# A change to a kernel

A Trainium2 kernel in Tile for eight cores. Each change is traced through the code before it is run; then its result is given, and at the end why.

## The inputs

From the reference program:

~~~python
D_MODEL = 2048
BATCH = 1
SEQ = 512
DEPTH = 1
GRID_W = 64
ROPE_THETA = 10000.0
RMS_EPS = 1e-6
Q_BLOCK = 128
N_HEADS_A = 8
N_KV_A = 2
HEAD_DIM_A = 128
GROUPS_A = N_HEADS_A // N_KV_A
N_HEADS_B = 8
Q_LORA = 512
KV_LORA = 512
NOPE_DIM_B = 128
ROPE_DIM_B = 64
V_DIM_B = 128
QK_DIM_B = NOPE_DIM_B + ROPE_DIM_B
D_FF = ((8 * D_MODEL // 3 + 255) // 256) * 256
PLE_DIM = 256
COL_SIZES = (
    N_HEADS_A * HEAD_DIM_A,
    N_KV_A * HEAD_DIM_A,
    N_KV_A * HEAD_DIM_A,
    Q_LORA,
    KV_LORA,
    ROPE_DIM_B,
    D_MODEL,
    D_MODEL,
)
IN_COLS = sum(COL_SIZES)
SPLITS = tuple(int(s) for s in np.cumsum(COL_SIZES)[:-1])
kernel_name = "hybrid_gqa_mla_gated_encoder_block"
_drawn_inputs = setup_float32
def setup_float32(seed: int = 0) -> dict:
    key = jax.random.key(0)
    ks = jax.random.split(key, 32)
    f32 = jnp.float32
    def w(k, shape, fan_in):
        return jax.random.normal(k, shape, f32) * (fan_in ** -0.5)
    def gain(k, n):
        return 1.0 + 0.02 * jax.random.normal(k, (DEPTH, n), f32)
    return {
        "x": jax.random.normal(ks[0], (BATCH, SEQ, D_MODEL), f32),
        "p": jax.random.normal(ks[1], (DEPTH, BATCH, SEQ, PLE_DIM), f32),
        "g_mix": gain(ks[2], D_MODEL),
        "w_in": w(ks[3], (DEPTH, D_MODEL, IN_COLS), D_MODEL),
        "q_norm_a": gain(ks[4], HEAD_DIM_A),
        "k_norm_a": gain(ks[5], HEAD_DIM_A),
        "q_a_norm": gain(ks[6], Q_LORA),
        "w_q_b": w(ks[7], (DEPTH, Q_LORA, N_HEADS_B * QK_DIM_B), Q_LORA),
        "kv_a_norm": gain(ks[8], KV_LORA),
        "w_kv_b": w(ks[9], (DEPTH, KV_LORA, N_HEADS_B * (NOPE_DIM_B + V_DIM_B)), KV_LORA),
        "w_a_out": w(ks[10], (DEPTH, N_HEADS_A * HEAD_DIM_A, D_MODEL), N_HEADS_A * HEAD_DIM_A),
        "w_b_out": w(ks[11], (DEPTH, N_HEADS_B * V_DIM_B, D_MODEL), N_HEADS_B * V_DIM_B),
        "w_o": w(ks[12], (DEPTH, D_MODEL, D_MODEL), D_MODEL),
        "g_ffn": gain(ks[13], D_MODEL),
        "w_gate_up": w(ks[14], (DEPTH, D_MODEL, 2 * D_FF), D_MODEL),
        "w_down": w(ks[15], (DEPTH, D_FF, D_MODEL), D_FF),
        "g_ple": gain(ks[16], D_MODEL),
        "w_ple_gate": w(ks[17], (DEPTH, D_MODEL, D_MODEL), D_MODEL),
        "w_ple_proj": w(ks[18], (DEPTH, PLE_DIM, D_MODEL), PLE_DIM),
        "g_ple_post": gain(ks[19], D_MODEL),
        "g_final": 1.0 + 0.02 * jax.random.normal(ks[20], (D_MODEL,), f32),
    }
def setup_float32(seed=0):
    import zlib
    import numpy as np
    out = dict(_drawn_inputs(seed))
    spreads = {}
    factors = {'g_mix': 8.0,
     'q_norm_a': 8.0,
     'k_norm_a': 8.0,
     'q_a_norm': 8.0,
     'kv_a_norm': 8.0,
     'g_ffn': 4.1,
     'g_ple': 64.0,
     'g_ple_post': 55.248,
     'g_final': 8.263}
    for name, (base, spread) in spreads.items():
        noise = np.random.default_rng([zlib.crc32(name.encode()), seed]).standard_normal(out[name].shape)
        drawn = base * np.exp(spread * noise) if base else spread * noise
        out[name] = __import__('jax').numpy.asarray(drawn.astype(out[name].dtype))
    for name, factor in factors.items():
        out[name] = (out[name] * factor).astype(out[name].dtype)
    return out
def setup_inputs():
    return {k: jnp.asarray(v).astype(jnp.bfloat16) for k, v in setup_float32(0).items()}
~~~

## The kernel

This version passes the check below.

~~~python
import numpy as np
import concourse.bass as bass
from concourse import mybir
from concourse.libnrt import PhysicalAddress, get_dma_mask_from_physical, logical_to_physical_core_id
F32 = mybir.dt.float32
BF = mybir.dt.bfloat16
F16 = mybir.dt.float16
FR = mybir.dt.float32r
ALU = mybir.AluOpType
ACT = mybir.ActivationFunctionType
AX = mybir.AxisListType
EPS = 1e-6
ALL = ("core_a", "core_b", "hbm")
def input_shard_spec():
    return {
        "w_q_b": (None, None, ALL),
        "w_kv_b": (None, None, ALL),
        "w_a_out": (None, None, ALL),
        "w_b_out": (None, None, ALL),
        "w_o": (None, None, ALL),
        "w_down": (None, None, ALL),
        "w_ple_gate": (None, None, ALL),
        "w_ple_proj": (None, None, ALL),
        "g_ffn": (None, ALL),
        "g_ple": (None, ALL),
        "g_ple_post": (None, ALL),
        "g_final": (ALL,),
    }
def rope_tables():
    row = np.repeat(np.arange(8, dtype=np.float32), 64)
    col = np.tile(np.arange(64, dtype=np.float32), 8)
    def cs(d):
        half = d // 2
        inv = (1.0 / (np.float32(10000.0) ** (np.arange(0, half, 2, dtype=np.float32) / half))).astype(np.float32)
        a = np.stack([row[:, None] * inv[None], col[:, None] * inv[None]], 1).astype(np.float32)
        return np.cos(a), np.sin(a)
    ca, sa = cs(128)
    cb, sn = cs(64)
    cbf = np.stack([cb, cb], 2).reshape(512, 64)
    sbf = np.stack([-sn, sn], 2).reshape(512, 64)
    t = np.concatenate([ca.reshape(512, 64), sa.reshape(512, 64), cbf, sbf], 1).astype(np.float32)
    return t.reshape(4, 128, 256).transpose(1, 0, 2).reshape(128, 1024).copy()
def kernel(tc, ins, outs):
    nc = tc.nc
    out = outs[0]
    G8 = [list(range(8))]
    V, A, T, P, SY = nc.vector, nc.scalar, nc.tensor, nc.gpsimd, nc.sync
    pid = nc.partition_id()
    rope_d = nc.inline_tensor(rope_tables(), name="rope_c")
    ET = mybir.EngineType
    sync_dep = lambda a, b, why: tc.add_manual_dep(
        a.ins, b.ins.name, mybir.DependencyInfo(mybir.DependencyClass.Sync, mybir.DependencyReason.DATA), reason=why
    )
    with (
        tc.sbuf_pool(name="main", bufs=1) as mp,
        tc.psum_pool(name="ps", bufs=8) as pp,
        tc.manual_schedule(engines={ET.PE, ET.Activation, ET.DVE, ET.Pool, ET.SP}),
    ):
        cnt = [0]
        wpool = [None]
        def sb(shape, dt, name, pool=None):
            return (pool or mp).tile(shape, dt, name=name)
        def wk(shape, dt, tag):
            cnt[0] += 1
            return wpool[0].tile(shape, dt, name=f"{tag}{cnt[0]}", tag=tag)
        def bank(shape, dt=F32):
            cnt[0] += 1
            return pp.tile(shape, dt, name=f"ps{cnt[0]}", tag="b")
        chain = []
        def load(dst, src, after=None, depth=2):
            i = SY.dma_start(dst, src)
            if len(chain) >= depth:
                sync_dep(i, chain[-depth], "load throttle")
            if after is not None:
                sync_dep(i, after, "load after exchange")
            chain.append(i)
            return i
        s1cm = tc.sbuf_pool(name="s1", bufs=1, side="right")
        s1 = s1cm.__enter__()
        w1cm = tc.sbuf_pool(name="w1", bufs=2, side="right")
        w1 = w1cm.__enter__()
        wpool[0] = w1
        s0cm = tc.sbuf_pool(name="s0", bufs=1)
        s0 = s0cm.__enter__()
        big = sb([128, 6 * 4096], F16, "big")
        off = [0]
        def carve(shape, dt):
            n = int(np.prod(shape[1:])) * mybir.dt.size(dt) // 2
            ap = big[:, off[0] : off[0] + n]
            off[0] += n
            assert off[0] <= 6 * 4096
            if dt != F16:
                ap = ap.bitcast(dt)
            return ap if len(shape) == 2 else ap.rearrange("p (a b) -> p a b", a=shape[1])
        wz = sb([128, 512], BF, "wz", s0)
        V.memset(wz[:], 0.0)
        actw = sb([128, 1], F32, "actw")
        xs = sb([128, 1024], BF, "xs", s0)
        xq = pid // 2
        xh = pid % 2
        identf = sb([128, 128], F32, "identf")
        grow = sb([16, 128], BF, "grow", s0)
        growl = sb([8, 128], BF, "growl", s0)
        rope = carve([128, 4, 256], F32)
        SY.dma_start(rope, rope_d[:, :].rearrange("p (t c) -> p t c", t=4))
        SY.dma_start(xs[:], ins["x"][0, bass.ds(xq * 128, 128), bass.ds(xh * 1024, 1024)])
        A.dma_start(grow[:], ins["g_mix"][0].rearrange("(a p) -> a p", p=128))
        A.dma_start(growl[0:4, :], ins["q_a_norm"][0].rearrange("(a p) -> a p", p=128))
        A.dma_start(growl[4:8, :], ins["kv_a_norm"][0].rearrange("(a p) -> a p", p=128))
        onesf = sb([128, 128], F32, "onesf")
        V.memset(onesf[:], 1.0)
        P.affine_select(identf[:], onesf[:], [[-1, 128]], ALU.is_equal, 0.0, base=0, channel_multiplier=1)
        A.activation(actw[:], wz[:, 0:1], ACT.Exp)
        gqk = sb([128, 2, 128], BF, "gqk", s1)
        warm = bank([128, 512])
        for _ in range(10):
            T.matmul(warm[:], wz[:, 0:128], wz[:], start=True, stop=True)
        win = ins["w_in"][0].rearrange("(k p) c -> p k c", p=128)
        wtq = sb([128, 16, 128], BF, "wtq", s0)
        wtk = sb([128, 16, 72], BF, "wtk", s0)
        wl = sb([128, 16, 128], BF, "wl", s0)
        wg = carve([128, 16, 512], BF)
        wgA = wg.rearrange("p (h k) c -> p h k c", h=2)
        winA = win.rearrange("p (h k) c -> p h k c", h=2)
        def load_wgA(q):
            return [(wgA[:, h, q * 4 : q * 4 + 4, 0:256], winA[:, h, q * 4 : q * 4 + 4, bass.ds(pid * 256 + 2624, 256)]) for h in range(2)]
        for d, src in load_wgA(0):
            SY.dma_start(d, src)
        wlA = wl[:].rearrange("p (h k) c -> p h k c", h=2)
        def load_wl(q):
            return [(wlA[:, h, q * 4 : q * 4 + 4, :], winA[:, h, q * 4 : q * 4 + 4, bass.ds(pid * 128 + 1536, 128)]) for h in range(2)]
        for d, src in load_wl(0):
            chain.append(SY.dma_start(d, src))
        xTp = [carve([128, 8, 256], F16) for _ in range(4)]
        xo = sb([128, 4, 256], BF, "xo")
        wq = sb([128, 4, 192], BF, "wq", s1)
        wkv = sb([128, 4, 256], BF, "wkv", s1)
        mhalf = sb([128, 16], F32, "mhalf")
        P.memset(mhalf[:], -0.5)
        grows = sb([128, 4, 256], BF, "grows")
        ringA = [sb([128, 4096], F16, f"ringA{h}") for h in range(2)]
        ringB = [sb([128, 4224], F16, "ringB0"), sb([128, 4608], F16, "ringB1")]
        rA = [ringA[q // 2][:, (q % 2) * 2048 : (q % 2) * 2048 + 2048].rearrange("p (s c) -> p s c", s=8) for q in range(4)]
        rB = [ringB[q // 2][:, (q % 2) * 2048 : (q % 2) * 2048 + 2048].rearrange("p (s c) -> p s c", s=8) for q in range(4)]
        lg = ringB[0][:].rearrange("p (s c) -> p s c", s=8)
        tmg = ringB[1][:].bitcast(F32).rearrange("p (s c) -> p s c", s=8)
        sst_shape = lambda i, q: (8, 2 if i == 2 else 1)
        sst = [[sb([128, *sst_shape(i, q)], F32, f"sst{i}{q}") for q in range(4)] for i in range(3)]
        sse_g = sb([128, 8, 4], F32, "sse_g")
        ssk_g = sb([128, 8, 4], F32, "ssk_g")
        actg = [[big[:, (h * 3 + g) * 4096 : (h * 3 + g + 1) * 4096].rearrange("p (s c) -> p s c", s=8) for g in range(3)] for h in range(2)]
        for q in range(4):
            V.memset(sst[2][q][:], 0.0)
        cc1 = tc.collective(
            replica_groups=G8,
            shared_outs=[sse_g[:], ringA[0][:], ringA[1][:], ringB[0][:], ringB[1][:]]
            + [a[:] for b in sst for a in b]
            + [ssk_g[:]]
            + [big[:, 6 * 4096 - 2 : 6 * 4096]],
            sems=48,
        )
        cc = cc1.__enter__()
        sems = list(cc.sems)
        def bcast(dst, src):
            s = sems.pop(0)
            if src.dtype == F16:
                dst, src = dst.bitcast(mybir.dt.uint16), src.bitcast(mybir.dt.uint16)
            inc = cc.remote_dma_broadcast_einops(dst, src, remote_sem=s, repeat="R p f -> S p R f")
            cc.wait_inc(s, inc, acquire=[dst])
        def send0(*pairs):
            s = sems.pop(0)
            for arm in tc.SwitchCoreId([ET.Pool], n=256):
                r = arm.logical % 8
                phys = [logical_to_physical_core_id(arm.logical - r + i, arm.node_id_4, trn_type="TRN2") for i in range(8)]
                masks = [get_dma_mask_from_physical(p, phys[0]) for p in phys]
                to = PhysicalAddress.from_phys(phys[0], node_id=arm.node_id_4)
                for dst, src in pairs:
                    cc.remote_dma(dst[:, r, :], src, remote_sem=s, pid=to.pnc, routing_id=to.rid, dma_engine_mask=masks[r])
                if r == 0:
                    cc.wait_inc(s, len(pairs) * sum(m.bit_count() for m in masks), acquire=[dst for dst, _ in pairs])
        onesr = sb([128, 128], FR, "onesr")
        V.tensor_copy(onesr[:], onesf[:])
        onesb = sb([128, 1], BF, "onesb")
        V.memset(onesb[:], 1.0)
        identb = sb([128, 128], BF, "identb")
        V.tensor_copy(identb[:], identf[:])
        ident = sb([128, 128], F16, "ident")
        V.tensor_copy(ident[:], identf[:])
        dg = sb([128, 4, 128], FR, "diag")
        def rstd(dst, ss, n, cols):
            P.tensor_scalar(dst, ss, 1.0 / n, EPS, op0=ALU.mult, op1=ALU.add)
            P.tensor_tensor(dst, dst, mhalf[:, 0:cols], op=ALU.pow)
        def row_diag(rcols, n):
            for t in range(n):
                V.tensor_scalar(dg[:, t, :], identf[:], rcols[:, t : t + 1], None, op0=ALU.mult)
        def row_bcast(dst, n):
            ps = bank([128, 512])
            T.matmul(ps[:, 0 : n * 128], onesr[:], dg[:, 0:n, :].rearrange("p t c -> p (t c)"), start=True, stop=True)
            A.copy(dst, ps[:, 0 : n * 128])
        gcol = sb([128, 24], F32, "gcol")
        glat = sb([128, 1], F32, "glat")
        gps = bank([128, 1024], BF)
        T.transpose(gps[:, 0:16], grow[:], identb[0:16, 0:16])
        V.tensor_copy(gcol[:, 0:16], gps[:, 0:16])
        ssx = sb([128, 4], F32, "ssx")
        tmq = sb([128, 4, 128], F32, "tmq", s1)
        tmo = sb([128, 4, 72], F32, "tmo", s1)
        sqa = sb([128, 256], F32, "sqa", s0)
        lps = bank([128, 512])
        gps01 = [bank([128, 512]) for _ in range(2)]
        gx = sb([128, 8], F32, "gx", s0)
        V.tensor_copy(gx[:], gcol[:, bass.ds(xh * 8, 8)])
        xsT = sb([128, 4, 256], F16, "xsT", s0)
        for j in range(4):
            ps = bank([128, 1024], BF)
            for i in range(2):
                T.transpose(ps[:, i * 128 : (i + 1) * 128], xs[:, (2 * j + i) * 128 : (2 * j + i + 1) * 128], identb[:])
            if j % 2 == 0:
                V.tensor_tensor(
                    xsT[:, j, :].rearrange("p (k c) -> p k c", k=2),
                    ps[:, 0:256].rearrange("p (k c) -> p k c", k=2),
                    gx[:, 2 * j : 2 * j + 2].unsqueeze(2).broadcast_to([128, 2, 128]),
                    op=ALU.mult,
                )
            else:
                for i in range(2):
                    ev = A.activation(xsT[:, j, i * 128 : (i + 1) * 128], ps[:, i * 128 : (i + 1) * 128], ACT.Copy, scale=gx[:, 2 * j + i : 2 * j + i + 1])
            bcast(xTp[j], xsT[:, j, :])
        for _ in range(12):
            T.matmul(warm[:], wz[:, 0:128], wz[:], start=True, stop=True)
        for d, src in load_wl(1):
            load(d, src, after=ev, depth=4)
        load(xo[:], ins["x"][0, :, bass.ds(pid * 256, 256)].rearrange("(t p) c -> p t c", p=128), depth=4)
        for i, n in enumerate(("q_norm_a", "k_norm_a")):
            SY.dma_start(gqk[:, i, :], ins[n][0:1, :].broadcast_to([128, 128]))
        load(wtk[:, :, 0:64], win[:, :, bass.ds(pid * 64 + 1024, 64)], depth=4)
        load(wtk[:, :, 64:72], win[:, :, bass.ds(pid * 8 + 2560, 8)], depth=4)
        for d, src in load_wgA(1):
            load(d, src, depth=4)
        wtqA = wtq[:].rearrange("p (h k) c -> p h k c", h=2)
        load(wtqA[:, 0], winA[:, 0, :, bass.ds(pid * 128, 128)], depth=4)
        xTv = [x.rearrange("p (t h) (i c) -> p t h i c", t=4, i=2) for x in xTp]
        def xrhs(k):
            return xTv[(k % 8) // 2][:, :, k // 8, k % 2, :]
        def xtile(k, t):
            return xTv[(k % 8) // 2][:, t, k // 8, k % 2, :]
        ks = [h * 8 + 2 * j + i for j in range(4) for h in range(2) for i in range(2)]
        def lat_mm(p):
            for k in ks[p * 4 : p * 4 + 4]:
                T.matmul(lps[:], wl[:, k, :], xrhs(k), start=(k == ks[0]), stop=(k == ks[-1]))
        def gate_mm(ps, g, k0, n):
            for k in ks[k0 : k0 + n]:
                T.matmul(ps[:], wg[:, k, g * 128 : (g + 1) * 128], xrhs(k), start=(k == ks[0]), stop=(k == ks[-1]))
        lout = sb([128, 528], F16, "lout", s1)
        sqz = sb([128, 512], BF, "sqz", s1)
        for p in range(4):
            if p < 2:
                gate_mm(gps01[0], 0, p * 4, 4)
                gate_mm(gps01[1], 1, p * 4, 4)
            lat_mm(p)
            if p == 0:
                T.transpose(gps[:, 16:24], growl[:], identb[0:8, 0:8])
                V.tensor_copy(gcol[:, 16:24], gps[:, 16:24])
                V.tensor_copy(glat[:], gcol[:, bass.ds(pid + 16, 1)])
        for t in range(4):
            V.tensor_tensor_reduce(
                out=sqa[:], in0=xo[:, t, :], in1=xo[:, t, :], scale=1.0, scalar=0.0, op0=ALU.mult, op1=ALU.add,
                accum_out=lout[:, 520 + 2 * t : 522 + 2 * t].bitcast(F32),
            )
        A.activation(lout[:, 0:512], lps[:], ACT.Copy, scale=glat[:])
        A.activation(sqz[:], lps[:], ACT.Square)
        def gate_chunks(g, n=4):
            ps = [gps01[g] if g < 2 else None]
            def mk(k0):
                def f():
                    if k0 == 0:
                        ps[0] = bank([128, 512])
                    gate_mm(ps[0], g, k0, n)
                return f
            def ev():
                z = wk([128, 512], F16, "gz")
                V.tensor_tensor(z[:], ps[0][:], RX[:], op=ALU.mult)
                A.activation(sig[:, g, :], z[:], ACT.Tanh, scale=0.5)
            return [mk(k0) for k0 in range(0, 16, n)], ev
        g0, g0e = gate_chunks(0)
        g1, g1e = gate_chunks(1)
        g2, g2e = gate_chunks(2)
        g3, g3e = gate_chunks(3, 2)
        def tm_group(dst, w, copy):
            ps = bank([128, 512])
            n = dst.shape[2]
            for t in range(4):
                for k in range(16):
                    T.matmul(ps[:, t * n : t * n + n], xtile(k, t), w[:, k, :], start=(k == 0), stop=(k == 15))
            copy(dst, ps[:, 0 : 4 * n].rearrange("p (t c) -> p t c", t=4))
        gn = sb([128, 2, 128], BF, "gn", s1)
        rpA = rope[:, :, 0:64].rearrange("p t (h d) -> p t h d", h=2)
        rpAs = rope[:, :, 64:128].rearrange("p t (h d) -> p t h d", h=2)
        ctB = rope[:, :, 128:192]
        stB = rope[:, :, 192:256]
        v5 = lambda a: a.rearrange("p t (h x d) -> p t h x d", h=2, x=2)
        ctA = [carve([128, 4, 128], F32) for _ in range(2)]
        stA = [carve([128, 4, 128], F32) for _ in range(2)]
        def tables_a(i, xs_=(0, 1)):
            for x in xs_:
                for h in range(2):
                    o = h * 64 + x * 32
                    oo = h * 64 + (1 - x) * 32
                    V.tensor_tensor(ctA[i][:, :, o : o + 32], rpA[:, :, h, :], gqk[:, i, o : o + 32].unsqueeze(1).broadcast_to([128, 4, 32]), op=ALU.mult)
                    gsrc = gn if x == 0 else gqk
                    V.tensor_tensor(stA[i][:, :, o : o + 32], rpAs[:, :, h, :], gsrc[:, i, oo : oo + 32].unsqueeze(1).broadcast_to([128, 4, 32]), op=ALU.mult)
        rx = sb([128, 4], F32, "rx")
        rx2 = sb([128, 4], F32, "rx2")
        ssp = bank([128, 512])
        for t in range(4):
            T.matmul(ssp[:, t : t + 1], sqz[:, t * 128 : (t + 1) * 128], onesb[:], start=True, stop=True)
        ev = V.tensor_copy(lout[:, 512:520].bitcast(F32), ssp[:, 0:4])
        bcast(lg, lout[:])
        load(wtqA[:, 1], winA[:, 1, :, bass.ds(pid * 128, 128)], after=ev, depth=4)
        load(wq[:], ins["w_q_b"][0].rearrange("(k p) c -> p k c", p=128), depth=4)
        tm_group(tmo[:], wtk, A.copy)
        for f in g0[2:]:
            f()
        ssko = sb([128, 4], F32, "ssko")
        ssjk = sb([128, 64], F32, "ssjk", s1)
        bcast(tmg, tmo[:].rearrange("p t c -> p (t c)"))
        sent = cc.last_trigger
        for t in range(4):
            ev = A.activation(ssjk[:], tmo[:, t, 0:64], ACT.Square, accum_out=ssko[:, t : t + 1])
            if t == 0:
                load(wkv[:], ins["w_kv_b"][0].rearrange("(k p) c -> p k c", p=128), after=ev, depth=4)
        bcast(ssk_g[:], ssko[:])
        V.tensor_scalar(gn[:], gqk[:], -1.0, None, op0=ALU.mult)
        tables_a(1)
        tables_a(0)
        psq = bank([128, 512])
        for h in range(2):
            if h == 1:
                g1[2]()
            for t in range(4):
                for k in range(h * 8, h * 8 + 8):
                    T.matmul(psq[:, t * 128 : t * 128 + 128], xtile(k, t), wtq[:, k, :], start=(k == 0 and t == 0), stop=(k == 15 and t == 3))
        A.copy(tmq[:], psq[:].rearrange("p (t c) -> p t c", t=4))
        ssl = sb([128, 2, 4], F32, "ssl")
        ssv = lg[:, :, 512:520].bitcast(F32).rearrange("p (a s) t -> p a t s", a=2)
        rl = sb([128, 2, 4], F32, "rl")
        sB = sb([128, 4], F32, "sB")
        nsB = sb([128, 4], F32, "nsB")
        rl8 = rl[:].rearrange("p a t -> p (a t)")
        def rx_chain():
            V.tensor_reduce(ssx[:], lg[:, :, 520:528].bitcast(F32).rearrange("p s t -> p t s"), axis=AX.X, op=ALU.add)
            V.tensor_reduce(ssl[:], ssv, axis=AX.X, op=ALU.add)
            rstd(rx[:], ssx[:], 2048, 4)
            P.tensor_tensor(rx2[:], rx[:], rx[:], op=ALU.mult)
            row_diag(rx, 4)
        def rl_chain():
            P.tensor_tensor(rl[:], ssl[:], rx2[:].unsqueeze(1).broadcast_to([128, 2, 4]), op=ALU.mult)
            rstd(rl8, rl8, 512, 8)
            P.tensor_tensor(rl[:], rl[:], rx[:].unsqueeze(1).broadcast_to([128, 2, 4]), op=ALU.mult)
            P.tensor_scalar(sB[:], rl[:, 0, :], 192.0**-0.5, None, op0=ALU.mult)
            P.tensor_scalar(nsB[:], rl[:, 0, :], -(192.0**-0.5), None, op0=ALU.mult)
        s0cm.__exit__(None, None, None)
        wgucm = tc.sbuf_pool(name="wgup", bufs=1)
        wgup = wgucm.__enter__()
        m1cm = tc.sbuf_pool(name="m1", bufs=1, reuse_waits="tile")
        m1 = m1cm.__enter__()
        wmcm = tc.sbuf_pool(name="wm", bufs=2, reuse_waits="tile")
        wm = wmcm.__enter__()
        wgu = [sb([128, 2, 16, 256], BF, f"wgu{i}", wgup) for i in range(2)]
        wpp = sb([128, 2, 256], BF, "wpp", m1)
        wa = sb([128, 8, 256], BF, "wa", m1)
        wb = sb([128, 8, 256], BF, "wb", m1)
        wo = sb([128, 16, 256], BF, "wo", m1)
        sig = sb([128, 4, 512], F16, "sig", m1)
        pin = sb([128, 4, 256], BF, "pin", s1)
        for q in range(2):
            load(wg[:, q * 8 : q * 8 + 8, 256:512], win[:, q * 8 : q * 8 + 8, bass.ds(pid * 256 + 4672, 256)], after=sent, depth=4)
        load(pin[:], ins["p"][0, 0].rearrange("(t p) c -> p t c", p=128), depth=4)
        load(wpp[:], ins["w_ple_proj"][0].rearrange("(k p) c -> p k c", p=128), depth=4)
        for i, n in enumerate(("g_ffn", "g_ple", "g_ple_post")):
            SY.dma_start(grows[:, i, :], ins[n][0:1, :].broadcast_to([128, 256]))
        SY.dma_start(grows[:, 3, :], ins["g_final"].rearrange("(o c) -> o c", o=1).broadcast_to([128, 256]))
        load(wa[:], ins["w_a_out"][0].rearrange("(k p) c -> p k c", p=128), depth=4)
        load(wb[:], ins["w_b_out"][0].rearrange("(k p) c -> p k c", p=128), depth=4)
        wov = ins["w_o"][0].rearrange("(k p) c -> p k c", p=128)
        for q in range(2):
            load(wo[:, q * 8 : q * 8 + 8, :], wov[:, q * 8 : q * 8 + 8, :], depth=4)
        wguv = ins["w_gate_up"][0].rearrange("(k p) c -> p k c", p=128)
        def load_gu(j, i, depth, after=None, qs=(0, 1)):
            for q in qs:
                load(wgu[j][:, i, q * 8 : q * 8 + 8, :], wguv[:, q * 8 : q * 8 + 8, bass.ds(pid * 704 + (i * 5632 + j * 256), 256)], depth=depth, after=after)
        load_gu(0, 0, 4)
        load_gu(0, 1, 4)
        load_gu(1, 0, 2)
        RX = sb([128, 512], F32, "RX", s1)
        def do_rope(E, dst, src, ct, st, t1, t2):
            E.tensor_tensor(t1, src, ct, op=ALU.mult)
            for x in range(2):
                E.tensor_tensor(v5(t2)[:, :, :, x, :], v5(src)[:, :, :, 1 - x, :], v5(st)[:, :, :, x, :], op=ALU.mult)
            E.tensor_tensor(dst, t1, t2, op=ALU.add)
        def transpose4(dst, src, d):
            ps = bank([128, 1024], F16)
            for t in range(4):
                T.transpose(ps[0:d, t * 128 : (t + 1) * 128], src[:, t, :], ident[:])
            A.copy(dst, ps[0:d, 0:512])
        def scale_chain(dst, ss, n):
            P.tensor_tensor(dst, ss, rx2[:], op=ALU.mult)
            rstd(dst, dst, n, 4)
            P.tensor_tensor(dst, dst, rx[:], op=ALU.mult)
        rp1 = carve([128, 4, 128], F32)
        rp2 = carve([128, 4, 128], F32)
        qr = sb([128, 4, 128], F16, "qr", s1)
        ssq = sb([128, 4], F32, "ssq")
        junk = sb([128, 128], F32, "junk", s1)
        for t in range(4):
            A.activation(junk[:], tmq[:, t, :], ACT.Square, accum_out=ssq[:, t : t + 1])
        sA = sb([128, 4], F32, "sA")
        nsA = sb([128, 4], F32, "nsA")
        rx_chain()
        rl_chain()
        do_rope(V, qr[:], tmq[:], ctA[0], stA[0], rp1, rp2)
        qTA = sb([128, 512], F16, "qTA", s1)
        kTA = sb([128, 512], F16, "kTA", s1)
        kpT = sb([64, 512], F16, "kpT", s1)
        qnT = sb([128, 512], F16, "qnT", s1)
        qpe = sb([128, 4, 64], F32, "qpe", s1)
        qpr = sb([128, 4, 64], F16, "qpr", s1)
        qpT = sb([64, 512], F16, "qpT", s1)
        kvB = sb([128, 4, 256], F16, "kvB", s1)
        knB = kvB[:, :, 0:128]
        vB = kvB[:, :, 128:256]
        knT = sb([128, 512], F16, "knT", s1)
        pr1 = sb([128, 4, 64], F32, "pr1", s1)
        pr2 = sb([128, 4, 64], F32, "pr2", s1)
        ps = bank([128, 4, 128])
        for t in range(4):
            for k in range(4):
                T.matmul(ps[:, t, 0:64], lg[:, k, t * 128 : (t + 1) * 128], wq[:, k, 128:192], start=(k == 0), stop=(k == 3))
        V.tensor_copy(qpe[:], ps[:, :, 0:64])
        ps = bank([128, 512])
        for k in range(4):
            T.matmul(ps[:], wq[:, k, 0:128], lg[:, k, 0:512], start=(k == 0), stop=(k == 3))
        A.copy(qnT[:], ps[:])
        for t2 in range(2):
            ps = bank([128, 2, 256])
            for t in range(2):
                tt = t2 * 2 + t
                for k in range(4):
                    T.matmul(ps[:, t, :], lg[:, 4 + k, tt * 128 : (tt + 1) * 128], wkv[:, k, :], start=(k == 0), stop=(k == 3))
            for t in range(2):
                tt = t2 * 2 + t
                A.activation(kvB[:, tt, :], ps[:, t, :], ACT.Copy, scale=rl[:, 1, tt : tt + 1])
        transpose4(qTA[:], qr, 128)
        row_bcast(RX[:], 4)
        tg = tmg.rearrange("p s (t c) -> p s t c", t=4)
        g4 = pid // 4
        kA = sb([128, 4, 128], F32, "kA", s1)
        ssk = sb([128, 4], F32, "ssk")
        rk = sb([128, 4], F32, "rk")
        V.tensor_reduce(ssk[:], ssk_g[:, bass.ds(g4 * 2, 2), :].rearrange("p s t -> p t s"), axis=AX.X, op=ALU.add)
        V.tensor_copy(kA[:].rearrange("p t (s c) -> p t s c", s=2), tg[:, bass.ds(g4 * 2, 2), :, 0:64].rearrange("p s t c -> p t s c"))
        scale_chain(rk[:], ssk[:], 128)
        scale_chain(sA[:], ssq[:], 128)
        P.tensor_scalar(nsA[:], sA[:], -(128.0**-0.5), None, op0=ALU.mult)
        P.tensor_scalar(sA[:], sA[:], 128.0**-0.5, None, op0=ALU.mult)
        do_rope(P, qpr[:], qpe[:], ctB, stB, pr1[:], pr2[:])
        kr = sb([128, 4, 128], F16, "kr", s1)
        krr = sb([128, 4, 64], F32, "krr", s1)
        kpr = sb([128, 4, 64], F16, "kpr", s1)
        vA = sb([128, 4, 128], F16, "vA", s1)
        do_rope(V, kA[:], kA[:], ctA[1], stA[1], rp1, rp2)
        V.tensor_tensor(kr[:], kA[:], rk[:].unsqueeze(2).broadcast_to([128, 4, 128]), op=ALU.mult)
        transpose4(knT[:], knB, 128)
        g1[3]()
        transpose4(kTA[:], kr, 128)
        g0e()
        V.tensor_copy(krr[:].rearrange("p t (s c) -> p t s c", s=8), tg[:, :, :, 64:72].rearrange("p s t c -> p t s c"))
        do_rope(V, krr[:], krr[:], ctB, stB, rp1[:, :, 0:64], rp2[:, :, 0:64])
        V.tensor_tensor(kpr[:], krr[:], rx[:].unsqueeze(2).broadcast_to([128, 4, 64]), op=ALU.mult)
        oout = [sb([128, 2, 128], F16, f"oout{q}", m1) for q in range(4)]
        units = [(0, 0), (0, 1), (0, 2), (1, 0), (1, 1), (0, 3), (1, 2), (1, 3)]
        st = [dict() for _ in units]
        pes = [sb([128, 512], F16, f"pe{i}", s1) for i in range(4)]
        ums = sb([128, 8], F32, "ums")
        unb = sb([128, 8], F32, "unb")
        urs = sb([128, 8], F32, "urs")
        def u_score(i):
            hd, qt = units[i]
            q0 = qt * 128
            ps = st[i]["ps"] = bank([128, 512])
            if hd == 0:
                T.matmul(ps[:], qTA[:, q0 : q0 + 128], kTA[:], start=True, stop=True)
            else:
                T.matmul(ps[:], qnT[:, q0 : q0 + 128], knT[:], start=True, stop=False)
                T.matmul(ps[:], qpT[:, q0 : q0 + 128], kpT[:], start=False, stop=True)
        def u_exp(i):
            hd, qt = units[i]
            s_, ns_ = (sA, nsA) if hd == 0 else (sB, nsB)
            ps, c = st[i]["ps"], slice(i, i + 1)
            V.reduce_max(ums[:, c], ps[:], axis=AX.X)
            V.tensor_tensor(unb[:, c], ums[:, c], ns_[:, qt : qt + 1], op=ALU.mult)
            A.activation(pes[i % 4][:], ps[:], ACT.Exp, bias=unb[:, c], scale=s_[:, qt : qt + 1], accum_out=urs[:, c])
        def u_dq(i):
            rc = wk([128, 1], F32, "rc")
            V.reciprocal(rc[:], urs[:, i : i + 1])
            dq = st[i]["dq"] = wk([128, 128], F16, "dq")
            V.tensor_scalar(dq[:], ident[:], rc[:], None, op0=ALU.mult)
        def u_transpose(i):
            dq = st[i]["dq"]
            ps = st[i]["pt_ps"] = bank([128, 4, 128])
            for k in range(4):
                T.matmul(ps[:, k, :], pes[i % 4][:, k * 128 : (k + 1) * 128], dq[:], start=True, stop=True)
        def u_ptcopy(i):
            pt = st[i]["pt"] = wk([128, 4, 128], F16, "pt")
            (V.tensor_copy if i == 7 else A.copy)(pt[:], st[i]["pt_ps"][:])
        def u_pv(i):
            hd, qt = units[i]
            po = bank([128, 512])
            v = vA if hd == 0 else vB
            for k in range(4):
                T.matmul(po[:, 0:128], v[:, k, :], st[i]["pt"][:, k, :], start=(k == 0), stop=(k == 3))
            A.copy(oout[qt][:, hd, :], po[:, 0:128])
            if hd == 1:
                bcast(rA[qt], oout[qt][:].rearrange("p h c -> p (h c)"))
        pT = sb([128, 2, 512], BF, "pT", s1)
        eg = sb([128, 4, 256], F32, "eg")
        esq = sb([128, 256], BF, "esq", s1)
        sse = sb([128, 4], F32, "sse")
        eps_ = []
        def e_transpose():
            for c in range(2):
                ps = bank([128, 1024], BF)
                for t in range(4):
                    T.transpose(ps[:, t * 128 : (t + 1) * 128], pin[:, t, c * 128 : (c + 1) * 128], identb[:])
                eps_.append(ps)
        def e_copy():
            for c in range(2):
                V.tensor_copy(pT[:, c, :], eps_[c][:, 0:512])
        epj = []
        def e_proj():
            for t in range(4):
                if t % 2 == 0:
                    epj.append(bank([128, 512]))
                for k in range(2):
                    T.matmul(epj[-1][:, (t % 2) * 256 : (t % 2) * 256 + 256], pT[:, k, t * 128 : (t + 1) * 128], wpp[:, k, :], start=(k == 0), stop=(k == 1))
        def e_ev():
            for t in range(4):
                ps = epj[t // 2][:, (t % 2) * 256 : (t % 2) * 256 + 256]
                A.activation(esq[:], ps, ACT.Square, accum_out=sse[:, t : t + 1])
                V.tensor_tensor(eg[:, t, :], ps, grows[:, 2, :], op=ALU.mult)
        g2[0]()
        u_score(0)
        u_score(1)
        u_exp(0)
        u_exp(1)
        g2[1]()
        transpose4(kpT[:], kpr, 64)
        transpose4(qpT[:], qpr, 64)
        for s in range(2):
            V.tensor_tensor(vA[:, :, s * 64 : s * 64 + 64], tg[:, bass.ds(g4 * 2 + (4 + s), 1), :, 0:64].rearrange("p s t c -> p (s t) c"), rx[:].unsqueeze(2).broadcast_to([128, 4, 64]), op=ALU.mult)
        u_score(2)
        u_dq(0)
        g2[2]()
        u_transpose(0)
        u_ptcopy(0)
        u_exp(2)
        u_dq(1)
        g1e()
        fillers = [[g2[3]], g3[0:2], g3[2:4], g3[4:6], [e_transpose, g3[6]], [g3[7]]]
        for i in range(6):
            if i + 3 < 8:
                u_score(i + 3)
            if i > 0:
                u_transpose(i)
                u_ptcopy(i)
            if i + 3 < 8:
                u_exp(i + 3)
            if i > 0:
                u_dq(i + 1)
            for f in fillers[i]:
                f()
            if i == 0:
                g2e()
            u_pv(i)
            if i == 4:
                e_copy()
        u_transpose(6)
        u_dq(7)
        u_transpose(7)
        u_ptcopy(6)
        u_ptcopy(7)
        e_proj()
        u_pv(6)
        u_pv(7)
        load_gu(1, 1, 2, cc.last_trigger, (0,))
        g3e()
        e_ev()
        wpool[0] = wm
        mout = [sb([128, 2, 128], F16, f"mout{q}", m1) for q in range(4)]
        h1 = sb([128, 4, 256], F32, "h1")
        hout = [sb([128, 256], F16, f"hout{q}") for q in range(4)]
        ssc = sb([128, 12], F32, "ssc")
        def merge(q):
            tok = slice(q * 128, q * 128 + 128)
            ps = bank([128, 2, 2, 128])
            for c in range(2):
                for i, w in enumerate((wa, wb)):
                    for r in range(8):
                        T.matmul(ps[:, c, i, :], w[:, r, c * 128 : (c + 1) * 128], rA[q][:, r, i * 128 : i * 128 + 128], start=(r == 0), stop=(r == 7))
            u1 = wk([128, 2, 128], F32, "mu1")
            V.scalar_tensor_tensor(u1[:], sig[:, 0:2, tok], 1.0, ps[:, :, 0, :], op0=ALU.add, op1=ALU.mult)
            u2 = wk([128, 2, 128], F32, "mu2")
            V.scalar_tensor_tensor(u2[:], sig[:, 2:4, tok], 1.0, ps[:, :, 1, :], op0=ALU.add, op1=ALU.mult)
            V.tensor_tensor(mout[q][:], u1[:], u2[:], op=ALU.add)
            bcast(rB[q], mout[q][:].rearrange("p c t -> p (c t)"))
        def send_h(stage, q, h, grow_i, ring):
            col = stage * 4 + q
            hg = wk([128, 256], F16, "hg")
            V.tensor_tensor(hg[:], h, grows[:, grow_i, :], op=ALU.mult)
            jk = wk([128, 256], BF, "hsq")
            A.activation(jk[:], h, ACT.Square, accum_out=ssc[:, col : col + 1])
            def pe():
                ps = bank([128, 1024], F16)
                for c in range(2):
                    T.transpose(ps[:, c * 128 : (c + 1) * 128], hg[:, c * 128 : (c + 1) * 128], ident[:])
                bcast(sst[stage][q][:], ssc[:, col : col + 1])
                V.tensor_copy(hout[q][:], ps[:, 0:256])
                bcast(ring, hout[q][:])
            return pe
        def wo_mm(q, mid=None):
            ps = bank([128, 512])
            for k in range(16):
                T.matmul(ps[:, 0:256], rB[q][:, k // 2, (k % 2) * 128 : (k % 2) * 128 + 128], wo[:, k, :], start=(k == 0), stop=(k == 15))
                if k == 9 and mid:
                    mid()
            V.scalar_tensor_tensor(h1[:, q, :], ps[:, 0:256], 0.5, xo[:, q, :], op0=ALU.mult, op1=ALU.add)
            return send_h(0, q, h1[:, q, :], 0, rA[q])
        nss = sb([128, 12], F32, "nss")
        nrr = sb([128, 12], F32, "nrr")
        nj = sb([128, 16], F32, "nj")
        def norm_ss(stage, q, m=1.0):
            col = stage * 4 + q
            w = sst_shape(stage, q)[1] * 8
            V.tensor_tensor_reduce(
                out=nj[:, 0:w], in0=sst[stage][q][:].rearrange("p s o -> p (s o)"), in1=onesf[:, 0:w], scale=m / 2048, scalar=m * EPS,
                op0=ALU.mult, op1=ALU.add, accum_out=nss[:, col : col + 1],
            )
        def norm_pow(stage, q, n=1):
            col = stage * 4 + q
            P.tensor_tensor(nrr[:, col : col + n], nss[:, col : col + n], mhalf[:, 0:n], op=ALU.pow)
        merge(0)
        merge(1)
        merge(2)
        bcast(sse_g[:], sse[:])
        merge(3)
        w1cm.__exit__(None, None, None)
        s1cm.__exit__(None, None, None)
        s2cm = tc.sbuf_pool(name="s2", bufs=1, side="right", reuse_waits="tile")
        s2 = s2cm.__enter__()
        wgu2 = sb([128, 16, 384], BF, "wgu2", s2)
        wdn = sb([128, 8, 5, 256], BF, "wdn", s2)
        wdn5 = sb([128, 4, 256], BF, "wdn5", s2)
        pe = wo_mm(0)
        pe = wo_mm(1, pe)
        pe = wo_mm(2, pe)
        pe = wo_mm(3, pe)
        norm_ss(0, 0)
        norm_ss(0, 1)
        norm_pow(0, 0, 2)
        row_diag(nrr[:, 0:2], 2)
        sset = sb([128, 4], F32, "sset")
        re = sb([128, 4], F32, "re")
        aout = [[None] * 3 for h in range(2)]
        def gu_w(j, i, k):
            if j < 4:
                return wgu[j // 2][:, i, k, (j % 2) * 128 : (j % 2) * 128 + 128]
            return wgu2[:, k, i * 128 : i * 128 + 128]
        def up_mm(hf, j, mid=None):
            hg = ringA[hf][:].rearrange("p (q s c) -> p q s c", q=2, s=8)
            ps = bank([128, 2, 2, 128])
            for i in range(2 if j < 5 else 1):
                for k in range(16):
                    w = gu_w(j, i, k) if j < 5 else wgu2[:, k, 256:384]
                    T.matmul(ps[:, i, :, :], w, hg[:, :, k // 2, (k % 2) * 128 : (k % 2) * 128 + 128], start=(k == 0), stop=(k == 15))
                    if mid and i == 0 and k == 9:
                        mid()
            return ps
        def up_ev(hf, j, ps, R):
            if j % 2 == 0:
                aout[hf][j // 2] = wk([128, 2, 256], F16, "aout")
            ao = aout[hf][j // 2]
            gu = wk([128, 2, 256], F32, "gu")
            if j < 5:
                n = 128
                V.tensor_tensor(gu[:], ps[:].rearrange("p i q t -> p i (q t)"), R[:].unsqueeze(1).broadcast_to([128, 2, 256]), op=ALU.mult)
            else:
                n = 64
                V.memset(ao[64:128, 1, :], 0.0)
                A.copy(gu[0:64, 1, :], ps[64:128, 0, :, :].rearrange("p q t -> p (q t)"))
                V.tensor_tensor(gu[0:64, 0, :], ps[0:64, 0, :, :].rearrange("p q t -> p (q t)"), R[0:64, :], op=ALU.mult)
                V.tensor_tensor(gu[0:64, 1, :], gu[0:64, 1, :], R[0:64, :], op=ALU.mult)
            th = wk([128, 256], F32, "th")
            A.activation(th[0:n], gu[0:n, 0, :], ACT.Tanh, scale=0.5)
            sg = wk([128, 256], F32, "sg")
            V.scalar_tensor_tensor(sg[0:n], th[0:n], 1.0, gu[0:n, 0, :], op0=ALU.add, op1=ALU.mult)
            V.tensor_tensor(ao[0:n, j % 2, :], sg[0:n], gu[0:n, 1, :], op=ALU.mult)
            if j % 2 == 1:
                bcast(actg[hf][j // 2], ao[:].rearrange("p j c -> p (j c)"))
        def pack5(hf):
            v = actg[hf][2].rearrange("p (i two) c -> p i two c", two=2)
            V.tensor_copy(v[64:128, :, 0, 256:512], v[0:64, :, 1, 256:512])
        R1 = [sb([128, 256], F32, f"R1{i}", s2) for i in range(2)]
        ps00 = up_mm(0, 0, pe)
        sent = cc.last_trigger
        row_bcast(R1[0][:], 2)
        load_gu(1, 1, 2, sent, (1,))
        for i in range(2):
            load(wgu2[:, :, i * 128 : i * 128 + 128], wguv[:, :, bass.ds(pid * 704 + (i * 5632 + 512), 128)], after=sent)
        for i in range(2):
            load(wgu2[:, :, 256 + i * 64 : 320 + i * 64], wguv[:, :, bass.ds(pid * 704 + (i * 5632 + 640), 64)])
        wdv = ins["w_down"][0].rearrange("(r f) c -> r f c", r=8)
        for r in range(8):
            load(wdn[:, r, :, :], wdv[r, 0:640].rearrange("(j p) c -> p j c", p=128))
        wd2 = wdv.rearrange("(i two) f c -> two f i c", two=2)
        for o in range(2):
            load(wdn5[o * 64 : o * 64 + 64, :, :], wd2[o, 640:704, :, :])
        wmcm.__exit__(None, None, None)
        m1cm.__exit__(None, None, None)
        s3cm = tc.sbuf_pool(name="s3", bufs=1)
        s3 = s3cm.__enter__()
        w2cm = tc.sbuf_pool(name="w2", bufs=2)
        w2 = w2cm.__enter__()
        wpool[0] = w2
        for hf in range(2):
            for j in range(6):
                ps = ps00 if hf == 0 and j == 0 else up_mm(hf, j)
                if hf == 1 and j == 0:
                    row_bcast(R1[1][:], 2)
                up_ev(hf, j, ps, R1[hf])
                if hf == 0 and j == 1:
                    norm_ss(0, 2)
                    norm_ss(0, 3)
                    norm_pow(0, 2, 2)
                if hf == 0 and j == 2:
                    row_diag(nrr[:, 2:4], 2)
                    V.tensor_reduce(sset[:], sse_g[:].rearrange("p s t -> p t s"), axis=AX.X, op=ALU.add)
                    rstd(re[:], sset[:], 2048, 4)
                    V.tensor_scalar(re[:], re[:], 0.5, None, op0=ALU.mult)
                if hf == 1 and j == 1:
                    pack5(0)
        wpg = sb([128, 16, 256], BF, "wpg", s3)
        load(wpg[:], ins["w_ple_gate"][0].rearrange("(k p) c -> p k c", p=128))
        h2 = sb([128, 4, 256], F32, "h2", s3)
        fout = [sb([128, 256], F16, f"fout{q}", s3) for q in range(4)]
        eg2 = sb([128, 4, 256], F16, "eg2", s3)
        wsum = sb([128, 4, 256], F16, "wsum", s3)
        for t in range(4):
            V.tensor_scalar(eg2[:, t, :], eg[:, t, :], re[:, t : t + 1], None, op0=ALU.mult)
        def ffn_down(q, mid=None):
            hf, t0 = q // 2, (q % 2) * 128
            ps = bank([128, 512])
            for j in range(5):
                for r in range(8):
                    o = (j % 2) * 256 + t0
                    T.matmul(ps[:, 0:256], actg[hf][j // 2][:, r, o : o + 128], wdn[:, r, j, :], start=(j == 0 and r == 0), stop=False)
                if j == 1 and mid:
                    mid()
            for i in range(4):
                T.matmul(ps[:, 0:256], actg[hf][2][:, 2 * i, 256 + t0 : 256 + t0 + 128], wdn5[:, i, :], start=False, stop=(i == 3))
            V.scalar_tensor_tensor(h2[:, q, :], ps[:, 0:256], 0.5, h1[:, q, :], op0=ALU.mult, op1=ALU.add)
            pe = send_h(1, q, h2[:, q, :], 1, rB[q])
            V.tensor_tensor(wsum[:, q, :], h2[:, q, :], eg2[:, q, :], op=ALU.add)
            return pe
        def ple_half(q, c):
            ps = bank([128, 512])
            for k in range(16):
                T.matmul(ps[:, 0:128], rB[q][:, k // 2, (k % 2) * 128 : (k % 2) * 128 + 128], wpg[:, k, c * 128 : c * 128 + 128], start=(k == 0), stop=(k == 15))
            return ps
        s3q = [sb([128, 2], F32, f"s3q{q}", s3) for q in range(4)]
        h3s = [sb([128, 256], F16, f"h3s{q}", s3) for q in range(4)]
        def ple_ev_half(q, c, ps, h3):
            x = slice(c * 128, c * 128 + 128)
            th = wk([128, 128], F16, "thh")
            A.activation(th[:], ps[:, 0:128], ACT.Tanh, scale=nrr[:, 4 + q : 5 + q])
            u = wk([128, 128], F16, "uh")
            V.tensor_tensor(u[:], th[:], eg2[:, q, x], op=ALU.mult)
            V.tensor_tensor(h3[:, x], u[:], wsum[:, q, x], op=ALU.add)
            V.tensor_tensor(fout[q][:, x], h3[:, x], grows[:, 3, x], op=ALU.mult)
            def sq():
                jk = wk([128, 128], F32, "hsqh")
                if c == 1:
                    A.activation(jk[:], h3[:, x], ACT.Square, accum_out=s3q[q][:, c : c + 1])
                else:
                    V.tensor_tensor_reduce(out=jk[:], in0=h3[:, x], in1=h3[:, x], scale=1.0, scalar=0.0, op0=ALU.mult, op1=ALU.add, accum_out=s3q[q][:, c : c + 1])
            return sq
        sqs = {}
        def ple_a(q, mid=None):
            ps = ple_half(q, 0)
            if mid:
                mid()
            sqs[q] = ple_ev_half(q, 0, ps, h3s[q])
        def ple_b(q, then=None):
            if q == 3:
                sqs[q]()
            sq = ple_ev_half(q, 1, ple_half(q, 1), h3s[q])
            if then:
                then()
            if q < 3:
                sqs[q]()
            sq()
            send0((rA[q], fout[q][:]), (sst[2][q][:], s3q[q][:]))
        def half_r(q):
            norm_ss(1, q, 4.0)
            norm_pow(1, q)
        def final_norm(q):
            norm_ss(2, q)
            norm_pow(2, q)
        fo = [big[:, q * 2048 : q * 2048 + 2048].bitcast(BF).rearrange("p (r c) -> p r c", r=8) for q in range(4)]
        def final(q, r0, r1, on_act=False):
            d, x, r = fo[q][:, r0:r1, :], rA[q][:, r0:r1, :], nrr[:, 8 + q : 9 + q]
            if on_act:
                A.activation(d, x, ACT.Copy, scale=r)
            else:
                V.tensor_scalar(d, x, r, None, op0=ALU.mult)
            SY.dma_start(out[0, q * 128 : q * 128 + 128, r0 * 256 : r1 * 256], d.rearrange("p r c -> p (r c)"))
        pe = ffn_down(0)
        for q in range(1, 4):
            pe = ffn_down(q, pe)
            if q == 1:
                pack5(1)
            if q == 2:
                half_r(0)
        half_r(1)
        ple_a(0, pe)
        ple_b(0)
        half_r(2)
        half_r(3)
        ple_a(1)
        ple_b(1)
        final_norm(0)
        ple_a(2)
        ple_b(2, lambda: final(0, 0, 3, on_act=True))
        final(0, 3, 8)
        norm_ss(2, 1)
        norm_pow(2, 1)
        ple_a(3)
        ple_b(3, lambda: final(1, 0, 2, on_act=True))
        final(1, 2, 8)
        final_norm(2)
        final(2, 0, 5)
        final(2, 5, 8, on_act=True)
        final_norm(3)
        final(3, 0, 3)
        final(3, 6, 8, on_act=True)
        final(3, 3, 6)
        cc1.__exit__(None, None, None)
        w2cm.__exit__(None, None, None)
        s3cm.__exit__(None, None, None)
        s2cm.__exit__(None, None, None)
        wgucm.__exit__(None, None, None)
~~~

## The check

Each version is built for the chip and then run in the instruction-level simulator with its race detector on. The run must end, and the outputs must be finite and agree with the reference within bounds. A version can fail by a data race, a semaphore race, a deadlock, NaN or inf, wrong values, a read of memory that it has not written, or a refusal by the build. The simulator fills memory that was never written with NaN and refuses most reads of bytes that still belong to an earlier tile. Tile gives a tile its slot at its first write; tiles of one tag take their slots in the order in which the code first writes them, while other ready work may be reordered; a deadlock over slots is found when the kernel is built. The race detector takes semaphore waits and drains, with what follows from them, as order. Queue order serves between TensorE's matmuls and transposes, except in the row-tile case below; on another engine it does not order a compute instruction's write after an earlier compute instruction's read, whatever the distance. It also counts as data races, when nothing orders them, two engines on one PSUM bank and 32-partition quadrant, reads included; two matmuls from different row tiles of one tiling mode into one bank and quadrant; and two Pool instructions in which different Q7 cores both read or both write the same 16 partitions, the cores being counted from each operand's start partition. A wait on an engine's compute instruction covers its earlier compute instructions. Most reads of SBUF or PSUM bytes last written under another tensor's name are refused, padding included.

## Change 1, to the kernel above

~~~diff
--- before.py
+++ after.py
@@ -238,7 +238,8 @@
         for d, src in load_wgA(1):
             load(d, src, depth=4)
         wtqA = wtq[:].rearrange("p (h k) c -> p h k c", h=2)
-        load(wtqA[:, 0], winA[:, 0, :, bass.ds(pid * 128, 128)], depth=4)
+        for h in range(2):
+            load(wtqA[:, h], winA[:, h, :, bass.ds(pid * 128, 128)], depth=5)
         xTv = [x.rearrange("p (t h) (i c) -> p t h i c", t=4, i=2) for x in xTp]
         def xrhs(k):
             return xTv[(k % 8) // 2][:, :, k // 8, k % 2, :]
@@ -316,8 +317,7 @@
             T.matmul(ssp[:, t : t + 1], sqz[:, t * 128 : (t + 1) * 128], onesb[:], start=True, stop=True)
         ev = V.tensor_copy(lout[:, 512:520].bitcast(F32), ssp[:, 0:4])
         bcast(lg, lout[:])
-        load(wtqA[:, 1], winA[:, 1, :, bass.ds(pid * 128, 128)], after=ev, depth=4)
-        load(wq[:], ins["w_q_b"][0].rearrange("(k p) c -> p k c", p=128), depth=4)
+        load(wq[:], ins["w_q_b"][0].rearrange("(k p) c -> p k c", p=128), after=ev, depth=5)
         tm_group(tmo[:], wtk, A.copy)
         for f in g0[2:]:
             f()
@@ -335,8 +335,6 @@
         tables_a(0)
         psq = bank([128, 512])
         for h in range(2):
-            if h == 1:
-                g1[2]()
             for t in range(4):
                 for k in range(h * 8, h * 8 + 8):
                     T.matmul(psq[:, t * 128 : t * 128 + 128], xtile(k, t), wtq[:, k, :], start=(k == 0 and t == 0), stop=(k == 15 and t == 3))
@@ -436,11 +434,13 @@
         for t in range(4):
             for k in range(4):
                 T.matmul(ps[:, t, 0:64], lg[:, k, t * 128 : (t + 1) * 128], wq[:, k, 128:192], start=(k == 0), stop=(k == 3))
-        V.tensor_copy(qpe[:], ps[:, :, 0:64])
+        psq = ps
         ps = bank([128, 512])
         for k in range(4):
             T.matmul(ps[:], wq[:, k, 0:128], lg[:, k, 0:512], start=(k == 0), stop=(k == 3))
         A.copy(qnT[:], ps[:])
+        g1[2]()
+        g1[3]()
         for t2 in range(2):
             ps = bank([128, 2, 256])
             for t in range(2):
@@ -459,8 +459,8 @@
         rk = sb([128, 4], F32, "rk")
         V.tensor_reduce(ssk[:], ssk_g[:, bass.ds(g4 * 2, 2), :].rearrange("p s t -> p t s"), axis=AX.X, op=ALU.add)
         V.tensor_copy(kA[:].rearrange("p t (s c) -> p t s c", s=2), tg[:, bass.ds(g4 * 2, 2), :, 0:64].rearrange("p s t c -> p t s c"))
+        scale_chain(sA[:], ssq[:], 128)
         scale_chain(rk[:], ssk[:], 128)
-        scale_chain(sA[:], ssq[:], 128)
         P.tensor_scalar(nsA[:], sA[:], -(128.0**-0.5), None, op0=ALU.mult)
         P.tensor_scalar(sA[:], sA[:], 128.0**-0.5, None, op0=ALU.mult)
         do_rope(P, qpr[:], qpe[:], ctB, stB, pr1[:], pr2[:])
@@ -471,7 +471,7 @@
         do_rope(V, kA[:], kA[:], ctA[1], stA[1], rp1, rp2)
         V.tensor_tensor(kr[:], kA[:], rk[:].unsqueeze(2).broadcast_to([128, 4, 128]), op=ALU.mult)
         transpose4(knT[:], knB, 128)
-        g1[3]()
+        V.tensor_copy(qpe[:], psq[:, :, 0:64])
         transpose4(kTA[:], kr, 128)
         g0e()
         V.tensor_copy(krr[:].rearrange("p t (s c) -> p t s c", s=8), tg[:, :, :, 64:72].rearrange("p s t c -> p t s c"))
~~~

### Trace

1. The hunks in order.
 - Hunk 1: both halves of `wtq` are loaded in one loop with `depth=5`. It touches `wtq` (pool s0), the `chain` list and the SP queue.
 - Hunk 2: the later load of `wtqA[:, 1]` with `after=ev` goes. `wq` takes `after=ev, depth=5`.
 - Hunk 3: `g1[2]()` leaves the `psq` loop.
 - Hunk 4: the copy into `qpe` is replaced by `psq = ps`, and `g1[2]()` and `g1[3]()` follow the `qnT` copy.
 - Hunk 5: `scale_chain(sA...)` moves before `scale_chain(rk...)`.
 - Hunk 6: `g1[3]()` goes from here, and `V.tensor_copy(qpe[:], psq[:, :, 0:64])` is placed after `transpose4(knT[:], knB, 128)`.

2. Loads, hunks 1 and 2. Does either `wtq` half lose a writer or gain a circular wait? For h=0 and h=1 the destinations are `wtq[:, 0:8, :]` and `wtq[:, 8:16, :]`, with sources `winA[:, h, :, pid*128 ...]`, the same shapes as before. `depth=5` makes each wait on `chain[-5]`, an older load on the same queue. `load_wl(1)` earlier waits on `ev`, the last xsT activation. That activation needs `xs`, `gcol` and `identb`, whose DMAs were issued earlier. No load waits on a later one.

3. The removed `after=ev` on the second half ordered only the start of that load. `wtq` is written nowhere else and sits in s0 until its exit, after its last matmul is coded. Nothing is overwritten. `wq` now waits on `ev = V.tensor_copy(lout[:, 512:520]...)`, which depends on `ssp`, `sqz` and `lps`, none of them on `wq`. The loads behind it on SP (`wkv`, gate columns 256:512) are needed only later, so this part closes.

4. Gate group 1, hunks 3, 4 and 6. Is any of its four chunks lost or reordered? `g1[0]` and `g1[1]` correspond to the inline `gate_mm(gps01[1], 1, p * 4, 4)` for p=0 and 1. Then `g1[2]` covers `ks[8:12]` and `g1[3]` covers `ks[12:16]`, where `stop` falls. Both precede `g1e()`, which comes after `u_dq(1)`. `gps01[1]` is one whole bank and nothing else starts a group in it. The sum is complete.

5. `psq` rebinding, hunk 4. Is the old `psq` needed after it? `A.copy(tmq[:], psq[:]...)` precedes the rebinding, so the first bank has been read already. The new `psq` is the `[128, 4, 128]` bank that holds the q rope columns, and the later `ps = bank(...)` only rebinds `ps`. That bank stays live past the `qnT`, two `kvB`, `qTA`, RX and `knT` banks. With `gps01[0]` and `gps01[1]` that makes three long-held banks out of eight; the others are drained by ACT copies that do not await the `qpe` copy. No slot cycle appears.

6. Pool order, hunk 5. `scale_chain(sA[:], ssq[:], 128)` reads `ssq`, from the four ACT squares of `tmq`, and `rx2`, `rx` from `rx_chain()`. All are coded earlier. `nsA` and the final `sA` scaling still follow. `rk` comes second and `kr` reads it afterwards. Swapping independent chains alters no value.

7. `qpe`, hunk 6. Who writes it before its first reader? Code order after the change is: `psq = ps` with no copy; kvB; `transpose4(qTA...)`; `row_bcast`; the `ssk` reduce; the `kA` copy; both chains; `nsA`; `sA`; then `do_rope(P, qpr[:], qpe[:], ctB, stB, pr1[:], pr2[:])`. Its first instruction is `E.tensor_tensor(t1, src, ct, op=ALU.mult)`, a Pool read of `qpe[:]`, all 4 x 64 fp32 of each partition. The `V.tensor_copy(qpe[:], ...)` comes only after the V rope of `kA`, `kr` and `transpose4(knT...)`.

8. Could another line fill `qpe` first? The only other mention is `qpe = sb([128, 4, 64], F32, "qpe", s1)`, which merely creates the tile. Could dependency tracking make Pool wait for the later copy? Dependencies follow traced order, so the later copy is at most a write after the read; Pool has no producer to wait for. A tile also gets its slot at its first write, and none has occurred at this read. The read therefore meets bytes never written under `qpe`, on every schedule. Finite junk or NaN would flow into `qpr`, `qpT` and the scores, but the read itself comes first.

9. Forecast: the loads, gate chunks, bank holding and Pool swap close. The one certain fault is the Pool rope reading `qpe` before its only write. It should be met as a read of unwritten memory, ahead of any NaN in an output; a refusal at build of the slotless read is the lesser alternative.

Verdict before the run: it reads memory that it has not written, or goes out of bounds (chance of passing: 3 in 100).

### Result

The version read memory that it had not written, or went out of bounds.

~~~text
concourse.bass_interp.WorkerFailure: Worker process crashed during simulation: 4 (exit code 1), 5 (exit code 1), 6 (exit code 1), 7 (exit code 1), 8 (exit code 1)
Worker 4 raised RuntimeError: Attempt to read data for sbuf tensor qpe_554 (id: 83) accessed memory that's uninitialized
(The other workers' errors are in this exception's `raised`, and on stderr.)
~~~

## Trying a fix

Steps 7 and 8 found it: `qpe_554` (id 83), which worker 4 reports as uninitialized, is the `qpe` read by the Pool rope before hunk 6's copy. The copy must precede that rope; moving the rope behind it keeps the copy's deferral on VectorE.

~~~diff
--- before.py
+++ after.py
@@ -464,5 +464,4 @@
         P.tensor_scalar(nsA[:], sA[:], -(128.0**-0.5), None, op0=ALU.mult)
         P.tensor_scalar(sA[:], sA[:], 128.0**-0.5, None, op0=ALU.mult)
-        do_rope(P, qpr[:], qpe[:], ctB, stB, pr1[:], pr2[:])
         kr = sb([128, 4, 128], F16, "kr", s1)
         krr = sb([128, 4, 64], F32, "krr", s1)
@@ -473,4 +472,5 @@
         transpose4(knT[:], knB, 128)
         V.tensor_copy(qpe[:], psq[:, :, 0:64])
+        do_rope(P, qpr[:], qpe[:], ctB, stB, pr1[:], pr2[:])
         transpose4(kTA[:], kr, 128)
         g0e()
~~~

The copy now gives the Pool rope a producer, and `qpr` is still complete before its transpose into `qpT`. No other Pool work lies between the old and new places, so that queue keeps its order. The remaining risk is the long-held `psq` bank: six later banks are first written before the copy, but ScalarE drains five and none waits on `qpe`; the `knT` bank is likewise drained. A hidden fault in the loads seems unlikely. Chance of passing: 88 in 100.

The patched version passed the check.

The pass confirms that the copy now feeds the Pool rope and that the long-held bank causes no deadlock; the patched version was not run on a chip. It cures the fault. The later `qpe` copy is kept in full; given up is the rope's earlier start, before the `kA` rope, `kr` and the `knT` transpose. Placing the copy directly before the old rope line would also serve, but would take back part of the delay.

## Why change 1 failed

The deciding rule comes from the check: memory that was not written may as a rule not be read. Tile derives its waits from the traced order. The passing kernel had the copy straight after the matmuls that fill the bank, ahead of the rope.

A chip would be harmed (not run). Nothing loads `qpe` before the Pool read, so stale SBUF bytes would go through `qpr` and `qpT` into every head-B score, without any error.

The trace in hindsight. Steps 7 and 8 decided it.

Step 2 has a slip: "needs `xs`, `gcol` and `identb`, whose DMAs were issued earlier". `identb` has no DMA; it is made by `V.tensor_copy(identb[:], identf[:])`, from `identf`, which Pool's `affine_select` writes. `gcol` is a V copy too, behind the `grow` DMA. Step 2's conclusion stands, as both are traced earlier.

The result settles step 9's doubt: the build did not refuse the read, the simulator stopped on it. The closings of steps 2 to 6 are supported by the patched version, which keeps those edits and passes. That includes step 5, since the new `psq` bank is still held past `transpose4(knT[:], knB, 128)`. No second fault showed.

To carry over. When a change moves a write of a tile later in the code, find every read, on every engine, that needs the bytes it writes, and check that the write is still coded before the first of them, because Tile makes a read wait only for writes traced earlier.
